# A change to a kernel

A Trainium2 kernel in Tile for eight cores. Each change is traced through the code before it is run; then its result is given, and at the end why.

## The inputs

From the reference program:

~~~python
D_MODEL = 1024
BATCH = 1
SEQ = 256
DEPTH = 1
RET_HEADS = 4
RET_DK = 128
RET_DV = 256
RET_QK = RET_HEADS * RET_DK
RET_V = RET_HEADS * RET_DV
RET_CHUNK = 128
MOBA_HEADS = 8
MOBA_DH = 128
MOBA_W = MOBA_HEADS * MOBA_DH
MOBA_BLOCK = 256
MOBA_TOPK = 3
MOBA_QCHUNK = 16
IN_WIDTHS = (RET_QK, RET_QK, RET_V, RET_V, MOBA_W, MOBA_W, MOBA_W, MOBA_W, D_MODEL, D_MODEL)
D_IN = sum(IN_WIDTHS)
NORM_EPS = 1e-6
kernel_name = "hybrid_retention_moba_gated"
_drawn_inputs = setup_float32
def setup_float32(seed: int = 0) -> dict:
    key = jax.random.key(0)
    ks = jax.random.split(key, 9)
    d = D_MODEL
    x = jax.random.normal(ks[0], (BATCH, SEQ, d), jnp.float32)
    ln_w = 1.0 + 0.02 * jax.random.normal(ks[1], (DEPTH, d), jnp.float32)
    w_in = jax.random.normal(ks[2], (DEPTH, d, D_IN), jnp.float32) * d ** -0.5
    ret_gn_w = 1.0 + 0.02 * jax.random.normal(ks[3], (DEPTH, RET_V), jnp.float32)
    w_ret_o = jax.random.normal(ks[4], (DEPTH, RET_V, d), jnp.float32) * RET_V ** -0.5
    w_moba_o = jax.random.normal(ks[5], (DEPTH, MOBA_W, d), jnp.float32) * MOBA_W ** -0.5
    w_out = jax.random.normal(ks[6], (DEPTH, d, d), jnp.float32) * d ** -0.5
    final_norm_w = 1.0 + 0.02 * jax.random.normal(ks[7], (d,), jnp.float32)
    return {"x": x, "ln_w": ln_w, "w_in": w_in, "ret_gn_w": ret_gn_w, "w_ret_o": w_ret_o,
            "w_moba_o": w_moba_o, "w_out": w_out, "final_norm_w": final_norm_w}
def setup_float32(seed=0):
    import zlib
    import numpy as np
    out = dict(_drawn_inputs(seed))
    spreads = {}
    factors = {'ln_w': 3.913, 'ret_gn_w': 8.0, 'final_norm_w': 2.867}
    for name, (base, spread) in spreads.items():
        noise = np.random.default_rng([zlib.crc32(name.encode()), seed]).standard_normal(out[name].shape)
        drawn = base * np.exp(spread * noise) if base else spread * noise
        out[name] = __import__('jax').numpy.asarray(drawn.astype(out[name].dtype))
    for name, factor in factors.items():
        out[name] = (out[name] * factor).astype(out[name].dtype)
    return out
def setup_inputs():
    return {k: jnp.asarray(v).astype(jnp.bfloat16) for k, v in setup_float32(0).items()}
~~~

## The kernel

This version passes the check below.

~~~python
import numpy as np
from concourse import mybir
import concourse.bass as bass
BF = mybir.dt.bfloat16
F32 = mybir.dt.float32
ACT = mybir.ActivationFunctionType
ALU = mybir.AluOpType
AX = mybir.AxisListType
ET = mybir.EngineType
GROUP = [list(range(8))]
EPS = 1e-6
CHUNKS = ((0, 0, 128), (1, 0, 64), (1, 64, 64))
DK_SCALE = 128.0 ** -0.5
NEG = -1e30
def input_shard_spec():
    eight = ("core_a", "core_b", "hbm")
    return {
        "w_ret_o": (None, None, eight),
        "w_moba_o": (None, None, eight),
        "w_out": (None, None, eight),
        "final_norm_w": (eight,),
    }
def _decays():
    par = np.zeros((8, 128, 4), np.float32)
    for core in range(4):
        for a in range(2):
            par[core, :, a] = 2.0 ** -(2 * core + a + 1)
        rate = -np.log1p(-(2.0 ** (-5.0 - core)))
        par[4 + core, :, 2] = rate
        par[4 + core, :, 3] = np.log(DK_SCALE) - 128.0 * rate
    return par
def kernel(tc, ins, outs):
    nc = tc.nc
    out = outs[0]
    x, w_in = ins["x"], ins["w_in"]
    par_d = nc.inline_tensor(_decays(), name="decays")
    with (
        tc.sbuf_pool(name="sb", bufs=1) as sb,
        tc.psum_pool(name="ps", bufs=6) as ps,
        tc.psum_pool(name="psg", bufs=2) as psg,
        tc.manual_schedule(engines={ET.PE, ET.Activation, ET.DVE, ET.SP}),
    ):
        def acc(shape=(128, 512), dt=F32, name="acc", pool=None):
            return (pool or ps).tile(list(shape), dt, name=name, tag="acc")
        def mm(o, l, r, start=True, stop=True):
            nc.tensor.matmul(o, l, r, start=start, stop=stop)
        xs = [sb.tile([128, 1024], BF, name=f"xs{t}") for t in range(2)]
        idn = sb.tile([128, 128], BF, name="idn")
        lnb = sb.tile([128, 8], BF, name="lnb")
        lnT = sb.tile([128, 8], F32, name="lnT")
        nc.sync.dma_start(out=xs[0][:], in_=x[0, 0:128, :])
        nc.sync.dma_start(out=lnb[:], in_=ins["ln_w"][0, :].rearrange("(p k) -> p k", k=8))
        nc.sync.dma_start(out=xs[1][:], in_=x[0, 128:256, :])
        nc.gpsimd.memset(idn[:], 1.0)
        nc.gpsimd.affine_select(
            out=idn[:], in_=idn[:], pattern=[[-1, 128]], compare_op=ALU.is_equal, fill=0.0, base=0, channel_multiplier=1
        )
        eps = sb.tile([128, 1], F32, name="eps")
        nc.vector.memset(eps[:], EPS)
        warm = sb.tile([128, 512], BF, name="warm")
        nc.vector.memset(warm[:], 0.0)
        ones = sb.tile([128, 128], BF, name="ones")
        nc.vector.memset(ones[:], 1.0)
        xq = [sb.tile([128, 128], BF, name=f"xq{t}") for t in range(2)]
        padt = sb.tile([128, 1], F32, name="padt")
        dummy = sb.tile([128, 1], F32, name="dummy")
        zall = [sb.tile([128, 9, 65], F32, name=f"zall{t}") for t in range(2)]
        for z_ in zall:
            nc.gpsimd.memset(z_[:, 8, 64:65], EPS)
        mhalf = sb.tile([128, 2], F32, name="mhalf")
        nc.gpsimd.memset(mhalf[:], -0.5)
        wA = sb.tile([128, 8, 256], BF, name="wA")
        act_id = nc.scalar.partition_id()
        act_col = (act_id % 4) * 256 + 1024 + ((7 - act_id) // 4) * 2048
        nc.scalar.dma_start(
            out=wA[:, 0:4, :], in_=w_in[0, :, bass.ds(act_col, 256)].rearrange("(p k) c -> p k c", k=8)[:, 0:4, :]
        )
        def rsqrt(o, i, add=None):
            if add is not None:
                nc.gpsimd.tensor_scalar(o, i, add, None, ALU.add)
                i = o
            nc.gpsimd.tensor_tensor(o, i, mhalf[:, 0 : o.shape[1]], ALU.pow)
        def table(func):
            nc.scalar.activation(dummy[:], eps[:], func)
        tabs = sb.tile([128, 512], F32, name="tabs")
        par = sb.tile([128, 4], F32, name="par")
        rel = sb.tile([128, 256], F32, name="rel")
        rel_m = sb.tile([128, 256], F32, name="rel_m")
        rel_r = sb.tile([128, 256], F32, name="rel_r")
        nc.gpsimd.iota(rel[:], pattern=[[-1, 256]], base=128, channel_multiplier=1, allow_small_or_imprecise_dtypes=True)
        for dst, step, fill, base in ((rel_m, -1, -NEG, 128), (rel_r, 1, NEG, 0)):
            nc.gpsimd.affine_select(
                out=dst[:],
                in_=rel[:],
                pattern=[[step, 256]],
                compare_op=ALU.is_ge,
                fill=fill,
                base=base,
                channel_multiplier=-step,
            )
        wB = sb.tile([128, 8, 256], BF, name="wB")
        wC = sb.tile([128, 8, 256], BF, name="wC")
        wD = sb.tile([128, 8, 256], BF, name="wD")
        wgr = sb.tile([128, 8, 128], BF, name="wgr")
        wgm = sb.tile([128, 8, 128], BF, name="wgm")
        wro = sb.tile([128, 4, 2, 128], BF, name="wro")
        wmo = sb.tile([128, 4, 2, 128], BF, name="wmo")
        wou = sb.tile([128, 8, 128], BF, name="wou")
        fnw = sb.tile([128, 128], BF, name="fnw")
        fnr = sb.tile([1, 128], BF, name="fnr")
        gnb = sb.tile([128, 2], BF, name="gnb")
        gnw = sb.tile([128, 2], F32, name="gnw")
        hT = sb.tile([128, 8, 256], BF, name="hT")
        ssq = sb.tile([128, 2], F32, name="ssq")
        msq = sb.tile([128, 2], F32, name="msq")
        hrst = sb.tile([128, 2], F32, name="hrst")
        rst = sb.tile([128, 2], F32, name="rst")
        junk = sb.tile([128, 1024], BF, name="junk")
        RB = sb.tile([128, 256], F32, name="RB")
        dg = sb.tile([128, 2, 2, 128], BF, name="dg")
        rhi = sb.tile([128, 2], BF, name="rhi")
        rlo = sb.tile([128, 2], F32, name="rlo")
        sg = sb.tile([128, 2, 256], F32, name="sg")
        mine = [sb.tile([128, t + 1, 2, 128 // (t + 1)], BF, name=f"mine{t}") for t in range(2)]
        every = [sb.tile([128, 8, 2, n], BF, name=f"every{i}") for i, (_, _, n) in enumerate(CHUNKS)]
        tg = sb.tile([128, 2, 256], F32, name="tg")
        ymine = [sb.tile([128, n], BF, name=f"ymine{i}") for i, (_, _, n) in enumerate(CHUNKS)]
        yall = [sb.tile([128, 8, 128], BF, name=f"yall{t}") for t in range(2)]
        zmine = [sb.tile([128, 65], F32, name=f"zmine{t}") for t in range(2)]
        def warmup(n, cols=512):
            pw = acc(name="pw")
            for i in range(n):
                mm(pw[:, 0:cols], warm[:, 0:128], warm[:, 0:cols])
        table(ACT.Tanh)
        warmup(5)
        for t in range(2):
            nc.scalar.activation(junk[:], xs[t][:], ACT.Square, scale=1.0 / 32, accum_out=ssq[:, t : t + 1])
        nc.vector.tensor_copy(lnT[:], lnb[:])
        for t, k0, k1 in ((0, 0, 4), (0, 4, 8), (1, 0, 4), (1, 4, 6), (1, 6, 8)):
            n = k1 - k0
            pt = acc((128, 512), BF, name="pt")
            xv = xs[t][:].rearrange("p (d k) -> p k d", k=8)
            for k in range(k0, k1):
                nc.tensor.transpose(pt[:, (k - k0) * 128 : (k - k0 + 1) * 128], xv[:, k, :], idn[:])
            if (t, k0) != (1, 6):
                nc.vector.tensor_tensor(
                    hT[:, k0:k1, t * 128 : (t + 1) * 128],
                    pt[:, 0 : n * 128].rearrange("p (k s) -> p k s", k=n),
                    lnT[:, k0:k1].unsqueeze(2).broadcast_to([128, n, 128]),
                    ALU.mult,
                )
            else:
                for k in range(k0, k1):
                    nc.scalar.activation(
                        hT[:, k, t * 128 : (t + 1) * 128],
                        pt[:, (k - k0) * 128 : (k - k0 + 1) * 128],
                        ACT.Copy,
                        scale=lnT[:, k : k + 1],
                    )
        nc.gpsimd.tensor_scalar(msq[:], ssq[:], EPS, None, ALU.add)
        rsqrt(rst[:], msq[:])
        nc.gpsimd.tensor_scalar(hrst[:], rst[:], 0.5, None, ALU.mult)
        nc.vector.tensor_copy(rhi[:], rst[:])
        nc.vector.tensor_tensor(rlo[:], rst[:], rhi[:], ALU.subtract)
        for i, r in enumerate((rst, rlo)):
            for t in range(2):
                nc.vector.tensor_scalar(dg[:, t, i, :], idn[:], r[:, t : t + 1], None, ALU.mult)
        def bcast_rstd():
            prb = acc((128, 256), name="prb", pool=psg)
            for t in range(2):
                for i in range(2):
                    mm(prb[:, t * 128 : (t + 1) * 128], ones[:], dg[:, t, i, :], start=(i == 0), stop=(i == 1))
            nc.scalar.activation(RB[:], prb[:], ACT.Copy)
        def wload(dst, col, n, k0=0, k1=8):
            src = w_in[0, :, bass.ds(col, n)].rearrange("(p k) c -> p k c", k=8)
            nc.sync.dma_start(out=dst[:, k0:k1, :], in_=src[:, k0:k1, :])
        def whalves(dst, col):
            wload(dst, col, 256, 0, 4)
            wload(dst, col, 256, 4, 8)
        sid = nc.sync.partition_id()
        p4 = sid % 4
        moba = (7 - sid) // 4
        b_col = p4 * 128 + moba * (p4 * 128 + 4096)
        c_col = p4 * 128 + 512 + moba * (p4 * 128 + 5632)
        d_col = p4 * 256 + 2048 + moba * 3072
        wload(wA, p4 * 256 + 1024 + moba * 2048, 256, 4, 8)
        whalves(wB, b_col)
        nc.sync.dma_start(out=par[:], in_=par_d[bass.ds(sid, 1), :, :].rearrange("a p c -> (a p) c"))
        whalves(wC, c_col)
        whalves(wD, d_col)
        nc.sync.dma_start(out=fnr[:], in_=ins["final_norm_w"][:].unsqueeze(0))
        nc.sync.dma_start(out=gnb[:], in_=ins["ret_gn_w"][0, bass.ds(p4 * 256, 256)].rearrange("(p c) -> p c", c=2))
        wload(wgr, sid * 128 + 7168, 128)
        wload(wgm, sid * 128 + 8192, 128)
        for dst, nm, pat in ((wro, "w_ret_o", "(h p c) n -> p h c n"), (wmo, "w_moba_o", "(h c p) n -> p h c n")):
            nc.sync.dma_start(out=dst[:], in_=ins[nm][0, :, :].rearrange(pat, p=128, c=2))
        def wou_load(k0, k1):
            src = ins["w_out"][0, :, :].rearrange("(k p) c -> p k c", p=128)
            nc.sync.dma_start(out=wou[:, k0:k1, :], in_=src[:, k0:k1, :])
        wou_load(0, 4)
        def projT(w, name, mid=None, pool=None):
            pp = acc((128, 256), name=name, pool=pool)
            mids = mid if isinstance(mid, dict) else {4: mid}
            for k in range(8):
                if mids.get(k) is not None:
                    mids[k]()
                mm(pp[:], w(k), hT[:, k, :], start=(k == 0), stop=(k == 7))
            return pp
        def cols(w, c0):
            return lambda k: w[:, k, c0 : c0 + 128]
        def projV(w, t, parts=1, mids={}):
            v = sb.tile([128, 256], BF, name=f"v{t}")
            n = 256 // parts
            for a in range(parts):
                pv = acc((128, n), name="pv")
                for k in range(8):
                    if (a, k) in mids:
                        mids[a, k]()
                    mm(
                        pv[:],
                        hT[:, k, t * 128 : (t + 1) * 128],
                        w[:, k, a * n : (a + 1) * n],
                        start=(k == 0),
                        stop=(k == 7),
                    )
                nc.scalar.activation(v[:, a * n : (a + 1) * n], pv[:], ACT.Copy, scale=rst[:, t : t + 1])
            return v
        def pad():
            nc.vector.memset(padt[0:1, 0:1], 0.0)
        def to_mine(t, c, src, other):
            def halves(a):
                return a.rearrange("p (h s) -> p h s", h=t + 1)
            nc.vector.tensor_tensor(mine[t][:, :, c, :], halves(src), halves(other), ALU.mult)
        def scaled(pp, name, dt=BF, s=None):
            o = sb.tile([128, 256], dt, name=name)
            if s is None:
                nc.vector.tensor_tensor(o[:], pp[:], RB[:], ALU.mult)
            else:
                nc.vector.scalar_tensor_tensor(o[:], pp[:], s, RB[:], ALU.mult, ALU.mult)
            return o
        def silu_a(pg, c):
            g = scaled(pg, f"g{c}", F32)
            th = sb.tile([128, 256], F32, name=f"th{c}")
            nc.scalar.activation(th[:], g[:], ACT.Tanh, scale=0.5)
            return g, th
        def silu_b(g, th, c):
            nc.vector.scalar_tensor_tensor(sg[:, c, :], th[:], 1.0, g[:], ALU.add, ALU.mult)
        def gate_proj(i, mid=None):
            return projT(cols((wgr, wgm)[i], 0), f"pgate{i}", mid, psg)
        def gate_act(pg, i):
            gs = scaled(pg, f"gs{i}", F32)
            if i == 0:
                nc.vector.memset(wou[0:1, 4, 0:1], 0.0)
            nc.scalar.activation(tg[:, i, :], gs[:], ACT.Tanh, scale=0.5)
        pid = nc.partition_id()
        for t in range(2):
            nc.gpsimd.tensor_scalar(xq[t][:], xs[t][:, bass.ds(pid * 128, 128)], 4.0, None, ALU.mult)
        with tc.If(pid < 4) as cmp:
            for a in range(2):
                nc.scalar.activation(tabs[:, a * 256 : (a + 1) * 256], rel_m[:], ACT.Copy, scale=par[:, a : a + 1])
            def scores(t):
                n = 128 * (t + 1)
                S = acc((128, 2, n), name="S")
                for a in range(2):
                    mm(S[:, a, :], qT[a][:, t * 128 : (t + 1) * 128], kT[a][:, 0:n])
                return S
            def softmax(S, t):
                n = 128 * (t + 1)
                nm = sb.tile([128, 2], F32, name=f"nm{t}")
                B = sb.tile([128, 2, n], F32, name=f"B{t}")
                for a in range(2):
                    nc.vector.tensor_tensor_reduce(
                        B[:, a, :],
                        S[:, a, :],
                        tabs[:, a * 256 + 256 - n : a * 256 + 256],
                        1.0,
                        -NEG,
                        ALU.add,
                        ALU.min,
                        nm[:, a : a + 1],
                    )
                P = sb.tile([128, 2, n], BF, name=f"P{t}")
                rs = sb.tile([128, 2], F32, name=f"rs{t}")
                for a in range(2):
                    nc.scalar.activation(
                        P[:, a, :], B[:, a, :], ACT.Exp, bias=nm[:, a : a + 1], scale=-1.0, accum_out=rs[:, a : a + 1]
                    )
                return P, rs
            def normdiag(rs, t):
                ri = sb.tile([128, 2], F32, name=f"ri{t}")
                nc.vector.reciprocal(ri[:], rs[:])
                di = sb.tile([128, 2, 128], BF, name=f"di{t}")
                for a in range(2):
                    nc.vector.tensor_scalar(di[:, a, :], idn[:], ri[:, a : a + 1], None, ALU.mult)
                return di
            def ptrans(P, di, t):
                PT = acc((128, 2, t + 1, 128), name="PT")
                for a in range(2):
                    for b in range(t + 1):
                        mm(PT[:, a, b, :], P[:, a, b * 128 : (b + 1) * 128], di[:, a, :])
                Ps = sb.tile([128, 2, t + 1, 128], BF, name=f"Ps{t}")
                nc.scalar.activation(Ps[:], PT[:], ACT.Copy)
                return Ps
            def pv_out(Ps, t, a):
                oT = acc((128, 128), name="oT")
                for b in range(t + 1):
                    mm(
                        oT[:],
                        v[b][:, a * 128 : (a + 1) * 128],
                        Ps[:, a, b, :],
                        start=(b == 0),
                        stop=(b == t),
                    )
                to_mine(t, a, oT[:], sg[:, a, t * 128 : (t + 1) * 128])
            pq0, pq1 = acc((128, 256), name="pq0"), acc((128, 256), name="pq1")
            for t in range(2):
                ts = slice(t * 128, (t + 1) * 128)
                for k0 in (0, 4):
                    for pq, c0 in ((pq0, 0), (pq1, 128)):
                        for k in range(k0, k0 + 4):
                            mm(pq[:, ts], wA[:, k, c0 : c0 + 128], hT[:, k, ts], start=(k == 0), stop=(k == 7))
            pk0 = projT(cols(wB, 0), "pk0", bcast_rstd)
            q0 = scaled(pq0, "mq0", s=-DK_SCALE)
            q1 = scaled(pq1, "mq1", s=-DK_SCALE)
            k0_ = scaled(pk0, "mk0")
            k1_ = scaled(projT(cols(wB, 128), "pk1"), "mk1")
            qT, kT = [q0, q1], [k0_, k1_]
            st = {}
            def all_scores():
                S0 = scores(0)
                st["p0"] = softmax(S0, 0)
                S1 = scores(1)
                st["p1"] = softmax(S1, 1)
            pg0 = projT(cols(wC, 0), "pg0", all_scores)
            (P0, rs0), (P1, rs1) = st["p0"], st["p1"]
            di0 = normdiag(rs0, 0)
            g0, th0 = silu_a(pg0, 0)
            pg1 = projT(cols(wC, 128), "pg1")
            Ps0 = ptrans(P0, di0, 0)
            g1, th1 = silu_a(pg1, 1)
            di1 = normdiag(rs1, 1)
            silu_b(g0, th0, 0)
            v = [projV(wD, 0, 2)]
            Ps1 = ptrans(P1, di1, 1)
            silu_b(g1, th1, 1)
            v.append(
                projV(wD, 1, 2, {(0, 2): lambda: pv_out(Ps0, 0, 0), (0, 7): lambda: pv_out(Ps0, 0, 1)})
            )
            pad()
            pgate = gate_proj(0, {1: lambda: pv_out(Ps1, 1, 0), 4: lambda: pv_out(Ps1, 1, 1)})
            gate_act(pgate, 0)
            gate_act(gate_proj(1), 1)
        with cmp.Else():
            v = [projV(wA, 0)]
            nc.scalar.activation(tabs[:, 0:256], rel_r[:], ACT.Exp, bias=par[:, 3:4], scale=par[:, 2:3])
            v.append(projV(wA, 1))
            pq = projT(cols(wB, 0), "pq", bcast_rstd)
            q = scaled(pq, "rq")
            kk = scaled(projT(cols(wC, 0), "pk"), "rk")
            A = []
            def inner():
                for b in range(2):
                    n = 256 - 128 * b
                    S = acc((128, 256), name="S")
                    mm(S[:, 0:n], kk[:, b * 128 : (b + 1) * 128], q[:, b * 128 : 256])
                    a_ = sb.tile([128, n], BF, name=f"A{b}")
                    nc.vector.tensor_tensor(a_[:], S[:, 0:n], tabs[:, 0:n], ALU.mult)
                    A.append(a_)
            def rawproj(w, t, mid, at=4):
                pv = acc((128, 256), name="pg")
                for k in range(8):
                    if k == at:
                        mid()
                    mm(pv[:], hT[:, k, t * 128 : (t + 1) * 128], w[:, k, :], start=(k == 0), stop=(k == 7))
                th = sb.tile([128, 256], F32, name=f"th{t}")
                nc.scalar.activation(th[:], pv[:], ACT.Tanh, scale=hrst[:, t : t + 1])
                return pv, th
            bs = sb.tile([128, 2, 6], F32, name="bs")
            mv = sb.tile([128, 2, 2], F32, name="mv")
            rsd = sb.tile([128, 2], F32, name="rsd")
            po = [acc((128, 256), name="po") for t in range(2)]
            def outputs():
                mm(po[0][:], A[0][:, 0:128], v[0][:])
                mm(po[1][:], A[0][:, 128:256], v[0][:], start=True, stop=False)
                mm(po[1][:], A[1][:], v[1][:], start=False, stop=True)
                for t in range(2):
                    nc.vector.bn_stats(bs[:, t, :], po[t][:])
                    nc.vector.bn_aggr(mv[:, t, :], bs[:, t, :])
                    nc.gpsimd.tensor_scalar(
                        rsd[:, t : t + 1], mv[:, t, 1:2], EPS, msq[:, t : t + 1], ALU.add, ALU.mult
                    )
                    rsqrt(rsd[:, t : t + 1], rsd[:, t : t + 1])
            u = [sb.tile([128, 256], F32, name=f"u{t}") for t in range(2)]
            on = [sb.tile([128, 256], BF, name=f"on{t}") for t in range(2)]
            dr = [sb.tile([128, 128], BF, name=f"dr{t}") for t in range(2)]
            def gated(t):
                pg, th = pgs[t]
                nc.vector.scalar_tensor_tensor(u[t][:], th[:], 1.0, pg[:], ALU.add, ALU.mult)
                nc.vector.scalar_tensor_tensor(on[t][:], po[t][:], mv[:, t, 0:1], u[t][:], ALU.subtract, ALU.mult)
            def flip(t):
                for c in range(2):
                    pT = acc((128, 128), name="pT")
                    mm(pT[:], on[t][:, c : c + 255 : 2], dr[t][:])
                    to_mine(t, c, pT[:], gnw[:, c : c + 1].broadcast_to([128, 128]))
            inner()
            pgs = [rawproj(wD, 0, outputs)]
            nc.gpsimd.tensor_copy(gnw[:], gnb[:])
            nc.scalar.activation(dr[0][:], idn[:], ACT.Copy, scale=rsd[:, 0:1])
            pgs.append(rawproj(wD, 1, lambda: None))
            nc.scalar.activation(dr[1][:], idn[:], ACT.Copy, scale=rsd[:, 1:2])
            gated(0)
            def first():
                nc.vector.scalar_tensor_tensor(u[1][:], pgs[1][1][:], 1.0, pgs[1][0][:], ALU.add, ALU.mult)
                pad()
                flip(0)
            pgate0 = gate_proj(0, {5: first})
            nc.vector.scalar_tensor_tensor(on[1][:], po[1][:], mv[:, 1, 0:1], u[1][:], ALU.subtract, ALU.mult)
            pgate1 = gate_proj(1, {5: lambda: flip(1)})
            warmup(7)
            gate_act(pgate0, 0)
            gate_act(pgate1, 1)
        wou_load(4, 8)
        with tc.collective(
            replica_groups=GROUP,
            shared_outs=[a[:] for a in every + yall] + [a[:, 0:8, :] for a in zall],
            sems=2 + 2 * len(CHUNKS),
        ) as cc:
            def allgather(i, dst, src, pat):
                inc = cc.remote_dma_broadcast_einops(dst, src, remote_sem=cc.sems[i], repeat=pat)
                cc.wait_inc(cc.sems[i], inc, acquire=[dst])
            for ci, (t, s0, n) in enumerate(CHUNKS):
                allgather(ci, every[ci][:], mine[t][:, s0 // n, :, :], "R p c s -> S p R c s")
            def combine(ci, t, s0, n, ys):
                nc.vector.tensor_tensor(ymine[ci][:], ys[0][:], ys[1][:], ALU.add)
                allgather(len(CHUNKS) + ci, yall[t][:, :, s0 : s0 + n], ymine[ci][:], "R p f -> S p R f")
            late = None
            for ci, (t, s0, n) in enumerate(CHUNKS):
                ys = []
                for i, w in enumerate((wro, wmo)):
                    pr = acc((128, n), name="pr")
                    for hh in range(4):
                        for c in range(2):
                            mm(
                                pr[:],
                                w[:, hh, c, :],
                                every[ci][:, (4 if i == 0 else 0) + hh, c, :],
                                start=(hh == 0 and c == 0),
                                stop=(hh == 3 and c == 1),
                            )
                    y = sb.tile([128, n], F32, name=f"y{ci}{i}")
                    nc.vector.scalar_tensor_tensor(
                        y[:], tg[:, i, t * 128 + s0 : t * 128 + s0 + n], 1.0, pr[:], ALU.add, ALU.mult
                    )
                    ys.append(y)
                    if late is not None:
                        combine(*late)
                        late = None
                late = (ci, t, s0, n, ys)
                if ci != 1:
                    combine(*late)
                    late = None
            table(ACT.Sqrt)
            pf = acc((128, 128), name="pf", pool=psg)
            mm(pf[:], ones[0:1, :], fnr[:])
            nc.scalar.activation(fnw[:], pf[:], ACT.Copy)
            for t in range(2):
                pz = acc((128, 128), name="pz")
                mm(pz[:], idn[:], xq[t][:], start=True, stop=False)
                for i in range(8):
                    mm(pz[:], yall[t][:, i, :], wou[:, i, :], start=False, stop=(i == 7))
                nc.vector.scalar_tensor_tensor(
                    zmine[t][:, 0:64].bitcast(BF), pz[:], 0.25, fnw[:], ALU.mult, ALU.mult
                )
                zj = sb.tile([128, 128], BF, name=f"zj{t}")
                nc.scalar.activation(zj[:], pz[:], ACT.Square, scale=1.0 / 128, accum_out=zmine[t][:, 64:65])
                allgather(2 * len(CHUNKS) + t, zall[t][:, 0:8, :], zmine[t][:], "R p f -> S p R f")
        fs = [sb.tile([128, 1], F32, name=f"fs{t}") for t in range(2)]
        fq = [sb.tile([128, 1], F32, name=f"fq{t}") for t in range(2)]
        fo = [sb.tile([128, 8, 128], BF, name=f"fo{t}") for t in range(2)]
        def total(t):
            nc.vector.tensor_reduce(fs[t][:], zall[t][:, :, 64], AX.X, ALU.add)
            nc.scalar.activation(fq[t][:], fs[t][:], ACT.Sqrt)
        def part(eng, t, q0, q1):
            o, i = fo[t][:, q0:q1, :], zall[t][:, q0:q1, 0:64].bitcast(BF)
            if eng is nc.vector:
                eng.tensor_scalar(o, i, fs[t][:], None, ALU.mult)
            else:
                eng.activation(o, i, ACT.Copy, scale=fs[t][:])
        total(0)
        for t in range(2):
            nc.vector.reciprocal(fs[t][:], fq[t][:])
            part(nc.vector, t, 0, 4)
            part(nc.scalar, t, 6, 8)
            if t == 0:
                total(1)
            part(nc.vector, t, 4, 6)
            for q in (0, 4):
                nc.sync.dma_start(
                    out=out[0, t * 128 : (t + 1) * 128, q * 128 : q * 128 + 512],
                    in_=fo[t][:, q : q + 4, :].rearrange("p q c -> p (q c)"),
                )
~~~

## The check

Each version is built for the chip and then run in the instruction-level simulator with its race detector on. The run must end, and the outputs must be finite and agree with the reference within bounds. A version can fail by a data race, a semaphore race, a deadlock, NaN or inf, wrong values, a read of memory that it has not written, or a refusal by the build. The simulator fills memory that was never written with NaN and refuses most reads of bytes that still belong to an earlier tile. Tile gives a tile its slot at its first write; tiles of one tag take their slots in the order in which the code first writes them, while other ready work may be reordered; a deadlock over slots is found when the kernel is built.

## Change 1, to the kernel above

~~~diff
--- before.py
+++ after.py
@@ -57,6 +57,7 @@
         )
         eps = sb.tile([128, 1], F32, name="eps")
         nc.vector.memset(eps[:], EPS)
+        fs = [sb.tile([128, 1], F32, name=f"fs{t}") for t in range(2)]
         warm = sb.tile([128, 512], BF, name="warm")
         nc.vector.memset(warm[:], 0.0)
         ones = sb.tile([128, 128], BF, name="ones")
@@ -472,9 +473,8 @@
                     zmine[t][:, 0:64].bitcast(BF), pz[:], 0.25, fnw[:], ALU.mult, ALU.mult
                 )
                 zj = sb.tile([128, 128], BF, name=f"zj{t}")
-                nc.scalar.activation(zj[:], pz[:], ACT.Square, scale=1.0 / 128, accum_out=zmine[t][:, 64:65])
+                nc.scalar.activation(zj[:], pz[:], ACT.Square, scale=1.0 / 128, accum_out=fs[t][:])
                 allgather(2 * len(CHUNKS) + t, zall[t][:, 0:8, :], zmine[t][:], "R p f -> S p R f")
-        fs = [sb.tile([128, 1], F32, name=f"fs{t}") for t in range(2)]
         fq = [sb.tile([128, 1], F32, name=f"fq{t}") for t in range(2)]
         fo = [sb.tile([128, 8, 128], BF, name=f"fo{t}") for t in range(2)]
         def total(t):
~~~

### Trace

1. The hunks in order.
   - Hunk 1 moves `fs = [sb.tile([128, 1], F32, name=f"fs{t}") for t in range(2)]` to just after `eps`. It touches pool `sb` (bufs=1) and tags fs0 and fs1.
   - Hunk 2 changes the Square's `accum_out` from `zmine[t][:, 64:65]` to `fs[t][:]`, and drops the later `fs` line. It touches zmine0/1 column 64, fs0/1, and what the last two allgathers send.

2. Does moving the `fs` allocation change anything by itself? A tile gets its slot at its first write, and the names fs0 and fs1 are distinct and used by no other tile. The footprint is unchanged at two [128, 1] F32 tiles. The name `fs` is bound before the collective block and is not rebound: the other names are `fq`, `fo`, `fnw` and `fnr`. This closes without effect.

3. Is the new operand legal? The Square reads `pz` in PSUM, writes `zj` in SBUF, and sends a [128, 1] F32 accumulator to SBUF. The old destination was likewise a [128, 1] F32 slice in SBUF, with a row of 65 elements instead of 1. The start is 4-byte aligned. Legal.

4. Who writes zmine[t] now? `zmine = [sb.tile([128, 65], F32, name=f"zmine{t}") for t in range(2)]` gives 65 words per partition. The only remaining writer is `zmine[t][:, 0:64].bitcast(BF), pz[:], 0.25, fnw[:]`, which fills words 0 to 63 as 128 bf16 values. Word 64 was filled by the accumulator output alone. A search for another writer of column 64 finds `nc.gpsimd.memset(z_[:, 8, 64:65], EPS)`, but that loop runs over `zall`, and touches row 8 of it, not zmine. So word 64 of zmine0 and zmine1 has no writer on any core.

5. Who reads word 64? `allgather(2 * len(CHUNKS) + t, zall[t][:, 0:8, :], zmine[t][:], "R p f -> S p R f")` sends the whole tile, 65 words per partition. For t=0, semaphore index 6, the source holds words 0..63 written and word 64 unwritten. For t=1, index 7, the same. The sems count 2 + 2*3 = 8 still covers indices 0 to 7, and the increments are unchanged, so no wait is left short.

6. Is the unwritten word refused at the send, or does it travel as NaN? The tile does have a slot, given at its first write of words 0..63, so the build has an address for it. The bytes of word 64 are memory that was never written in this kernel unless another tile once owned them; with bufs=1 and a distinct name per tile, zmine0 has its own slot, so no earlier tile's data lies there. The simulator fills such memory with NaN. The stated refusal concerns bytes that still belong to an earlier tile, which is not the case here. The remote DMA copies bytes without arithmetic, so the NaN is carried to `zall[t][:, r, 64]` for r = 0..7.

7. What consumes it? `nc.vector.tensor_reduce(fs[t][:], zall[t][:, :, 64], AX.X, ALU.add)` sums nine values per partition: eight NaN from the cores and EPS from row 8. The result is NaN. Then `nc.scalar.activation(fq[t][:], fs[t][:], ACT.Sqrt)` likely gives NaN: the Trainium skill's ScalarE page classes NaN inputs as a per-function special result, and states NaN for exp; the reciprocal inverts it and both `part` engines then scale by that. Every element of `fo` would be NaN.

8. Does the accumulator value in fs[t] rescue anything? It holds only this core's sum of squares over its 128 columns, and `total(t)` overwrites fs[t] before any read. The WAW between ScalarE's accumulator write and VectorE's reduce is tracked by tile access history, and the reduce also needs the allgather's arrival. Thus no race arises, and the value is simply lost. In addition, fs[t] is written and never read in between, which is harmless.

9. Does the missing accumulator dependency let the send go early? The send now depends on VectorE's write of words 0..63 only. The Square still reads `pz`, and its bank pair with the VectorE read is serialized as before. The remaining uses of `pz` and `zj` are unchanged. No deadlock follows: the wait chain only loses an edge.

10. Weighing. The fault is certain on every schedule: both zmine tiles are sent with column 64 unwritten, and the sum of squares reaches no core. It is met first at the remote DMA reading zmine[0], a read of memory never written. Whether it is reported there as an uninitialized read, or only when the NaN shows in `tensor_reduce`, Sqrt or the output, turns on how the simulator treats a DMA source. With the stated behaviour, a fill of NaN rather than a refusal for bytes of a live, partly written tile, the NaN is the likelier first report; a refusal of the read is the second. The forecast is NaN on the way to the output.

Verdict before the run: it produces NaN or inf (chance of passing: 2 in 100).

### Result

The version read memory that it had not written, or went out of bounds.

~~~text
concourse.bass_interp.WorkerFailure: Worker process crashed during simulation: 1 (exit code 1), 2 (exit code 1), 4 (exit code 1), 6 (exit code 1), 8 (exit code 1)
Worker 1 raised RuntimeError: Attempt to read data for sbuf tensor zmine0_183 (id: 63) accessed memory that's partially uninitialized
(The other workers' errors are in this exception's `raised`, and on stderr.)
~~~

## Trying a fix

Steps 4 and 5 found it: `zmine0_183` is zmine[0], whose word 64 lost its writer before the allgather reads all 65 words. Worker 1 reports the read itself, step 10's second possibility. A copy from `fs[t]` supplies the word and keeps the new accumulator destination.

~~~diff
--- before.py
+++ after.py
@@ -475,4 +475,5 @@
                 zj = sb.tile([128, 128], BF, name=f"zj{t}")
                 nc.scalar.activation(zj[:], pz[:], ACT.Square, scale=1.0 / 128, accum_out=fs[t][:])
+                nc.vector.tensor_copy(zmine[t][:, 64:65], fs[t][:])
                 allgather(2 * len(CHUNKS) + t, zall[t][:, 0:8, :], zmine[t][:], "R p f -> S p R f")
         fq = [sb.tile([128, 1], F32, name=f"fq{t}") for t in range(2)]
~~~

The copy fills word 64 of both tiles before each send, so all 65 words are written and the float32 sum passes unchanged. VectorE gains a wait for the Square, which needs nothing later from VectorE, so no cycle arises. The later `tensor_reduce` overwrites `fs[t]` after the copy on the same engine. No tile or semaphore is added. A small risk is an untracked dependency on the accumulator output, though the original send relied on one too. Chance of passing: 95 in 100.

The patched version passed the check.

The run confirms that the word lacked only a writer: with the copy, both sends and the norm pass, and the early `fs` line does no harm. The patched version was not run on a chip. The patch cures the fault and keeps both hunks. It gives up the direct write: the sum takes an extra VectorE copy, which waits for the Square. Copying on ScalarE, behind the Square, is another place, untested.

## Why change 1 failed

The rule is the check's: a version can fail by a read of memory that it has not written, and the message shows that the source of this `allgather` counts even when only part of a live tile is unwritten. Before the change, the Square's accumulator output and the VectorE write together filled each row, and the send waited for both.

The refusal is the simulator's. A chip without one would send whatever the last word held, and each core's sum of squares would be missing from the norm, so the output would be wrong (not run).

The trace in hindsight. The trace found the fault, but not how it fails: NaN was predicted and the read itself was refused. Steps 4 and 5 decide the case and hold. Step 6 is false in "The remote DMA copies bytes without arithmetic, so the NaN is carried": the simulator raised on the read of the source, so that send carried nothing. Its limit, "The stated refusal concerns bytes that still belong to an earlier tile", left out unwritten bytes of a live tile, although the check lists a read of memory that the version has not written as a failure of its own. Step 10 repeats this in "the NaN is the likelier first report"; its second possibility is what happened. Step 7's chain through Sqrt was therefore not reached. Step 9 is false in "the wait chain only loses an edge": as step 8 says, the `tensor_reduce` now also comes after the Square, since both write `fs[t]`. That edge closes no cycle.

To carry over. When a change redirects one of several writers that together fill a tile, list the words still written and compare them with every read of the tile, sends included. The simulator refuses a partly unwritten SBUF source of a broadcast with `repeat=`, as in this `allgather`, at the read itself, before any NaN can travel.
